# A change to a kernel

A Trainium2 kernel in raw Bass. Each change is traced through the code before it is run; then its result is given, and at the end why.

## The inputs

From the reference program:

~~~python
D_MODEL = 1024
BATCH = 1
SEQ = 256
DEPTH = 1
SSD_HEADS = 16
SSD_HEAD_DIM = 64
SSD_INNER = SSD_HEADS * SSD_HEAD_DIM
SSD_GROUPS = 2
SSD_STATE = 128
SSD_CONV = 4
SSD_CHUNK = 128
CONV_CH = SSD_INNER + 2 * SSD_GROUPS * SSD_STATE
SB_HEADS = 8
SB_HEAD_DIM = 64
SB_INNER = SB_HEADS * SB_HEAD_DIM
SB_BLOCK = 128
N_BRANCH = 2
MEM_LEN = 256
XA_HEADS = 4
XA_HEAD_DIM = 128
XA_INNER = XA_HEADS * XA_HEAD_DIM
N_EXPERTS = 32
TOP_K = 4
D_FF = D_MODEL
SWIGLU_LIMIT = 7.0
SWIGLU_ALPHA = 1.702
MOE_BLOCK = 256
EPS = 1e-6
SPLIT_Z = SSD_INNER
SPLIT_XBC = SPLIT_Z + CONV_CH
SPLIT_DT = SPLIT_XBC + SSD_HEADS
SPLIT_Q = SPLIT_DT + SB_INNER
SPLIT_K = SPLIT_Q + SB_INNER
SPLIT_V = SPLIT_K + SB_INNER
N_IN = SPLIT_V + N_BRANCH * D_MODEL
kernel_name = "hybrid_ssd_stickbreak_moe_block"
~~~

The reference program's inputs, by name, type and shape:

~~~text
x: float32 [1, 256, 1024]
mem: float32 [1, 256, 1024]
g_mix: float32 [1, 1024]
w_in: float32 [1, 1024, 6160]
conv_w: float32 [1, 4, 1536]
conv_b: float32 [1, 1536]
dt_bias: float32 [1, 16]
a_log: float32 [1, 16]
d_skip: float32 [1, 16]
g_ssd: float32 [1, 1024]
w_ssd_out: float32 [1, 1024, 1024]
w_sb_out: float32 [1, 512, 1024]
w_out: float32 [1, 1024, 1024]
g_xattn: float32 [1, 1024]
g_mem: float32 [1, 1024]
w_xq: float32 [1, 1024, 512]
w_xkv: float32 [1, 1024, 1024]
w_xo: float32 [1, 512, 1024]
g_moe: float32 [1, 1024]
w_router: float32 [1, 1024, 32]
b_router: float32 [1, 32]
w_gu: float32 [1, 32, 1024, 2048]
b_gu: float32 [1, 32, 2048]
w_down: float32 [1, 32, 1024, 1024]
b_down: float32 [1, 32, 1024]
g_final: float32 [1024]
~~~

## The kernel

This version passes the check below. Parts that the changes do not touch are left out, as marked.

~~~python
from contextlib import ExitStack
import numpy as np
import concourse.bass as bass
from concourse import mybir
F32 = mybir.dt.float32
F32R = mybir.dt.float32r
BF16 = mybir.dt.bfloat16
U32 = mybir.dt.uint32
I32 = mybir.dt.int32
ALU = mybir.AluOpType
ACT = mybir.ActivationFunctionType
AX = mybir.AxisListType
P = 128
D = 1024
T = 256
TB = T // P
KD = D // P
EPS = 1e-6
H_SSD, PD, NST, GRP = 16, 64, 128, 2
# ... lines 20 to 23 left out
H_XA, DX = 4, 128
NE, TOPK, FF = 32, 4, 1024
# ... lines 26 to 34 left out
SW = 512
SLOTS = 64
GE = 4
BODY = 8
NIT = NE // BODY
NPASS = T // SLOTS
# ... lines 41 to 44 left out
GU_PR = KD // 2
EXP_PR = GU_PR + FF // P // 4
# ... lines 47 to 61 left out
STRIPES = stripes()
# ... lines 63 to 65 left out
CHUNKS = [(n, c) for n, st in enumerate(STRIPES) for c in range(st[3] // 4)]
# ... lines 67 to 69 left out
FRONT_CH = len(CHUNKS)
# ... lines 71 to 74 left out
    before = EMPTIED[:EMPTIED.index(n) + 1]
# ... lines 76 to 104 left out
PAIR_ORDER = [1, X_SLOT // 2, KV_SMALL, halves_pair(FRONT_CH - 3), 0, GATES_XN,
              halves_pair(FRONT_CH - 2), halves_pair(FRONT_CH - 1)]
STEP_PR = BODY * EXP_PR
# ... lines 108 to 110 left out
DN_PR = EXP_PR - GU_PR
SPARE_PR, XCQ_PR = OLD_PAIRS, OLD_PAIRS + 1
MAIN_PR = NE * EXP_PR
def gu_at(n, c):
    return c if n == 0 else n * EXP_PR - DN_PR + c
# ... lines 116 to 122 stand in the diff
    return 16 if m == ONCE else 16 * (turn(m) // PAIRS + 1)
def last_user(m):
    r = turn(m) - PAIRS
    return r if r < ONCE else r + 1
# ... lines 127 to 136 left out
def build(nc, x, mem, g_mix, w_in, conv_w, conv_b, dt_bias, a_log, d_skip, g_ssd, w_ssd_out,
# ... lines 138 to 142 left out
    with ctx:
        def sb(name, shape, dt=F32):
            return ctx.enter_context(nc.sbuf_tensor(name, shape, dt))
        def sem(name):
            return ctx.enter_context(nc.semaphore(name))
        def aligned():
            return -(-nc.sbuf_base // 32) * 32
        aligned_of = {}
        ring_at = aligned()
        ring = sb("ring", [P, RING, CH])
        h_at = aligned()
# ... lines 154 to 168 left out
        xs = sb("xs", [P, TB, D])
# ... lines 170 to 172 left out
        gates_at = aligned()
# ... lines 174 to 178 left out
        scr = sb("scr", [P, 4, 512])
# ... lines 180 to 206 left out
        gateT = sb("gateT", [2 * NE, TB, P])
        cnt_f = sb("cnt_f", [P, 1])
        cnt_i = sb("cnt_i", [P, 1], I32)
        w_dt = nc.alloc_sbuf_tensor_at("w_dt", [P, KD, H_SSD], F32, offset=aligned_of["xs"])
        w_dt_hi, w_dt_lo = (nc.alloc_sbuf_tensor_at(f"w_dt_{part}", [P, KD, H_SSD], F32R,
                                                    offset=aligned_of["junk"] + i * KD * H_SSD * 4)
# ... lines 213 to 217 left out
        o_hi, o_lo = (nc.alloc_sbuf_tensor_at(f"o_{name}", [P, H_XA, T], F32R,
                                              offset=aligned_of["scr"] + i * H_XA * T * 4)
# ... lines 220 to 235 left out
        dfac = scr[:, 0:2, :]
        efac = scr[:, 2:4, :]
        s0 = scr[:, 0:2, :]
        dtT = scr[0:H_SSD, 2, 0:T]
# ... lines 240 to 244 left out
        xqT = kT
        hn2 = gates[:, 0, :].rearrange("p (b d) -> p b d", b=TB)
        prob = gates[:, 0, :].rearrange("p (u m) -> p u m", m=T)
        probT = gates[:, 1, :].rearrange("p (h m t) -> p h m t", h=H_XA, m=TB)
# ... lines 249 to 256 stand in the diff
        ul = xbuf[:, 512:1024]
        sg = xbuf[:, 1024:1536]
        actv = xbuf[:, 1536:2048]
# ... lines 260 to 265 stand in the diff
        hotT = scr[:, 3, 2 * P:4 * P].rearrange("p (b t) -> p b t", b=TB)
        sel = scr[:, 3, 0:GE * SLOTS].rearrange("p (e s) -> p e s", e=GE)
        def pair_rows(t):
            return t[:].rearrange("p b (c q k) -> p b c k q", q=P, k=2)
# ... lines 270 to 287 left out
        ps = ctx.enter_context(nc.psum_tensor("ps", [P, 8, 512], F32))
        x_in, prm_in, dtw_in, mem_in, late_in, moe_in, gf_in = map(
            sem, ("x_in", "prm_in", "dtw_in", "mem_in", "late_in", "moe_in", "gf_in"))
        slot_full = [sem(f"slot_full{i}") for i in range(RING_SPLIT)]
        pair_full = [sem(f"pair_full{i}") for i in range(PAIRS)]
        over_full = [sem(f"over_full{i}") for i in range(OLD_PAIRS)]
        chunk_used = sem("chunk_used")
        consts = sem("consts")
        sq_done = sem("sq_done")
        rstd, mean_sq = sem("rstd"), sem("mean_sq")
        hi_ready, xhi_ready, xlo_ready = sem("hi_ready"), sem("xhi_ready"), sem("xlo_ready")
        lo_ready = {"dve": sem("lo_ready_dve"), "pool": sem("lo_ready_pool")}
        normed, normed_act, sq_dve = sem("normed"), sem("normed_act"), sem("sq_dve")
        tr_done, tr_out = sem("tr_done"), sem("tr_out")
        x_hi, x_hi_dve, x_lo, y_hi, y_lo, m_hi, m_lo, h_hi, h_lo = map(
            sem, ("x_hi", "x_hi_dve", "x_lo", "y_hi", "y_lo", "m_hi", "m_lo", "h_hi", "h_lo"))
        table_in = sem("table_in")
        pt_done, pcol_ready = sem("pt_done"), sem("pcol_ready")
        tap_out, conv_done, silu_done = sem("tap_out"), sem("conv_done"), sem("silu_done")
        stripe_out = {"act": sem("stripe_out_act"), "dve": sem("stripe_out_dve"), "conv": conv_done}
        dt_hi, dt_lo, dt_chan, dt_taken = map(sem, ("dt_hi", "dt_lo", "dt_chan", "dt_taken"))
        dt_proj, dt_raw, dt_exp, dt_log, a_ready, da_ready = map(
            sem, ("dt_proj", "dt_raw", "dt_exp", "dt_log", "a_ready", "da_ready"))
        cs_done, cs_exp, cb_done, cbm_ready = map(sem, ("cs_done", "cs_exp", "cb_done", "cbm_ready"))
        xs_tr, xs_out, xdt_ready = sem("xs_tr"), sem("xs_out"), sem("xdt_ready")
        d_ready, seg_done, e_ready, g_ready, ydiag = map(
            sem, ("d_ready", "seg_done", "e_ready", "g_ready", "ydiag"))
        y_taken = sem("y_taken")
        xw_ready, st_done, st_out, yoff_done, yoff_taken = map(
            sem, ("xw_ready", "st_done", "st_out", "yoff_done", "yoff_taken"))
        silu_z, gate_sig, y_full = sem("silu_z"), sem("gate_sig"), sem("y_full")
        sb_lg, sb_exp, sb_log, sb_sp, sb_acc, sb_min, sb_w, sb_wm, sb_o, sb_out = map(
            sem, ("sb_lg", "sb_exp", "sb_log", "sb_sp", "sb_acc", "sb_min", "sb_w", "sb_wm", "sb_o", "sb_out"))
        xa_lg, xa_max, xa_exp, xa_prob, xa_tr, xa_trout, xa_o, xa_oout, xa_olo = map(
            sem, ("xa_lg", "xa_max", "xa_exp", "xa_prob", "xa_tr", "xa_trout", "xa_o", "xa_oout", "xa_olo"))
        xq_half, xq_out, xa_trout_dve, xo_half, h2_added, h2_act, h2_dve, wr_ready = map(
            sem, ("xq_half", "xq_out", "xa_trout_dve", "xo_half", "h2_added", "h2_act", "h2_dve", "wr_ready"))
        rt_done, rt_max, rt_exp, rt_mask, rk_done, rk_ready, gt_out = map(
            sem, ("rt_done", "rt_max", "rt_exp", "rt_mask", "rk_done", "rk_ready", "gt_out"))
        hot_ready, gathered, gather_out = sem("hot_ready"), sem("gathered"), sem("gather_out")
        gl_ready, gu_read, sg_ready, act_ready = map(
            sem, ("gl_ready", "gu_read", "sg_ready", "act_ready"))
        ht_done, ht_out, at_done, at_out, yb_ready, comb_done, y_done, yb_last, up_ready, \
            gatehot_made, sel_ready = map(
            sem, ("ht_done", "ht_out", "at_done", "at_out", "yb_ready", "comb_done", "y_done",
                  "yb_last", "up_ready", "gatehot_made",
                  "sel_ready"))
# ... lines 335 to 340 stand in the diff
            for k in tiles:
                eng.wait_ge(hi_ready, hi_count(m, k))
                c = slice(k * SW, (k + 1) * SW)
                ops.tensor_tensor(w_lo[:, m % SPLIT, c], ring_slot(m)[:, c], w_hi[:, m % SPLIT, c],
                                  ALU.subtract).then_inc(lo_ready[name], 1)
        def overflow_cond(eng):
            eng.wait_ge(rk_ready, 2)
            return eng.value_load(cnt_i[0:1, 0:1], min_val=0, max_val=T) > SLOTS
        @block.sync
        def _(sp_):
# ... lines 351 to 353 left out
            def fetch_down(w, e, c, full, tail=None):
                src = w_down[0, bass.ds(e, 1), c * 4 * P:(c + 1) * 4 * P, :].rearrange("e (p k) n -> p (e k) n", p=P)
                dst = w.rearrange("p a (k n) -> p (a k) n", k=2)
                if tail is None:
                    sp_.dma_start(dst, src).then_inc(full, 16)
                else:
                    sp_.dma_start(dst[:, 0:2, :], src[:, 0:2, :]).then_inc(full, 16)
                    sp_.dma_start(dst[:, 2:4, :], src[:, 2:4, :]).then_inc(tail, 16)
# ... lines 362 to 367 left out
            for m, (n, c) in enumerate(CHUNKS):
                _, mat, col, _, _, _ = STRIPES[n]
# ... lines 370 to 375 left out
                if m == RING_SPLIT - 1:
                    sp_.dma_start(w_dt[:], w_in[0, :, COL_DT:COL_Q].rearrange("(k p) n -> p k n", p=P)
                                  ).then_inc(dtw_in, 16)
                    for i, vec in enumerate((dt_bias, a_log, d_skip)):
                        sp_.dma_start(head_rows[:, i, :], vec[0].partition_broadcast(P)).then_inc(dtw_in, 16)
                if m == RING_SPLIT + 1:
# ... lines 382 to 385 left out
                    sp_.dma_start(brt[:], b_router[0].partition_broadcast(P)).then_inc(late_in, 16)
# ... lines 387 to 392 left out
                if m == CHUNK_AT[(FIRST["xk"], 1)]:
                    sp_.wait_ge(sb_o, 4)
                    for i in range(4):
                        sp_.dma_start(bgu[quadrant(i), :], b_gu[0, :, i * SW:(i + 1) * SW]).then_inc(moe_in, 16)
                if m == CHUNK_AT[(FIRST["xv"], 0)]:
                    sp_.wait_ge(chunk_used, products_done(FIRST["sb_out"] + 2))
                    fetch_down(pair_home(XCQ_PR), 0, 1, pair_full[XCQ_PR])
            def first_free(q):
# ... lines 401 to 403 left out
                elif PAIR_ORDER[q] == X_SLOT // 2:
                    eng, count = lo_count(LAST_RAW + 2)
                    sp_.wait_ge(lo_ready[eng], count)
                    sp_.wait_ge(chunk_used, products_done(FIRST["xq"]))
                elif PAIR_ORDER[q] == KV_SMALL:
                    sp_.wait_ge(normed, NORMED[TR_MERGED])
                    sp_.wait_ge(xa_lg, H_XA)
                    sp_.wait_ge(chunk_used, products_done(FIRST["xv"]))
                elif PAIR_ORDER[q] == GATES_XN:
                    sp_.wait_ge(xa_o, 2)
                else:
                    sp_.wait_ge(chunk_used, next(m for m in range(FRONT_CH - SPLIT, FRONT_CH)
                                                 if PAIR_ORDER[q] == halves_pair(m)) + 1)
            def pair_free(m):
                if m < OLD_PAIRS:
                    first_free(m)
                elif m == ONCE:
# ... lines 421 to 423 left out
                else:
                    sp_.wait_ge(chunk_used, FRONT_CH + last_user(m) + 1)
            for n in range(NE + 1):
                for c in range(GU_PR):
                    if n < NE:
# ... lines 429 to 436 stand in the diff
                    sp_.dma_start(gfin, g_final.partition_broadcast(P)).then_inc(gf_in, 16)
                for c in range(DN_PR):
                    if n >= 2:
                        m = dn_at(n - 1, c)
# ... lines 441 to 443 left out
            def overflow_pairs(it, g):
                for j in range(BODY):
                    for c in range(EXP_PR):
                        m = j * EXP_PR + c
                        sp_.wait_ge(chunk_used, it * STEP_PR + (FRONT_CH + MAIN_PR + m - OLD_PAIRS + 1))
                        w, full = pair_home(m % OLD_PAIRS), over_full[m % OLD_PAIRS]
                        if c < GU_PR:
                            fetch_gate_up(w, g * BODY + j, c, full)
                        else:
                            fetch_down(w, g * BODY + j, c - GU_PR, full)
            with sp_.If(overflow_cond(sp_)):
                sp_.wait_ge(chunk_used, FRONT_CH + MAIN_PR)
# ... lines 456 to 461 stand in the diff
            sp_.wait_ge(out_sem, 16 * TB)
        @block.gpsimd
        def _(pool):
            def root(name, c0, cols, width, dve_sums=0):
# ... lines 466 to 497 left out
            for i in range(4):
# ... lines 499 to 501 left out
                nc.gpsimd.tensor_copy(identx[quadrant(i), 0:NPASS * NE].rearrange("p (a e) -> p a e", e=NE),
                                      one.unsqueeze(1).broadcast_to([NE, NPASS, NE])).then_inc(consts, 1)
                pool.wait_ge(consts, 5 + 4 + 2 + 2 * i + 1)
                nc.gpsimd.tensor_copy(identx[quadrant(i), NPASS * NE:], one[:, 0:TABW - NPASS * NE]).then_inc(consts, 1)
# ... lines 506 to 508 left out
            root("y", 4, 4, D // GRP)
            low_part(pool, nc.gpsimd, "pool", 23)
            root("mem", 2, 2, D)
            for m in range(24, 38):
                low_part(pool, nc.gpsimd, "pool", m)
            root("h1", 8, 2, D, 2)
# ... lines 515 to 520 stand in the diff
        @block.tensor
        def _(pe):
            mm = nc.tensor.matmul
            xT, memT2, sbT2, oT2 = (xT_hi, xT_lo), (mem_hi, mem_lo), (sb_hi, sb_lo), (o_hi, o_lo)
            def stripe(n, src, parts=(0, 1), tr=None, tiles=None, blocks=range(TB)):
# ... lines 526 to 530 left out
                if tr is not None and parts[0] == 0:
                    pe.wait_ge(xlo_ready, XLO[tr][0])
                for c in parts if kt > 4 else (0,):
                    if tr is not None and c:
# ... lines 535 to 545 left out
            def channel_products(n, src, c, b0, tiles):
# ... lines 547 to 563 left out
                i.then_inc(chunk_used, 1)
            def first_products(c, b0, passes):
# ... lines 566 to 582 left out
                i.then_inc(chunk_used, 1)
# ... lines 584 to 597 left out
            def token_products(n, src, c, b0, tiles, blocks=range(TB)):
# ... lines 599 to 612 left out
                if b == TB - 1:
                    i.then_inc(chunk_used, 1)
# ... lines 615 to 876 left out
            def bias(e):
                for i in range(4):
                    q, half = i // 2, i % 2
                    mm(ps[64 * half:64 * half + 64, 4 + q, :], sel[quadrant(i), e, :], bgu[quadrant(i), :],
                       start=True, stop=False, skip_group_check=True)
            ones_products(WARM[2], 4)
            pe.wait_ge(rt_mask, 2)
            mm(ps[:, 7, 0:NE], u_strict[:], mask[:, 0, :], start=True, stop=True)
            mm(ps[:, 7, NE:2 * NE], ones[:], mask[:, 0, :], start=True, stop=False)
            mm(ps[:, 7, NE:2 * NE], u_strict[:], mask[:, 1, :], start=False, stop=True).then_inc(rk_done, 1)
# ... lines 887 to 897 stand in the diff
                    pe.wait_ge(hot_ready, 1)
# ... lines 899 to 908 stand in the diff
                    for half in range(2):
                        t = mm(ps[quadrant(half), 6, b * P:(b + 1) * P], gate_d[:, b, :], ident[:],
                               start=True, stop=True)
                t.then_inc(rk_done, 1)
            def combine(done=comb_done, each=False):
                for b in range(TB):
                    if b and each:
                        i.then_inc(done, 1)
                    for half in range(2):
                        r = slice(64 * half, 64 * half + 64)
                        i = mm(ps[:, 2 * b + half, :], hotT[r, b, :], yb[r, :], start=False, stop=False,
                               skip_group_check=True)
                i.then_inc(done, 1)
            def down_bias(b):
                for half in range(2):
                    mm(ps[:, 2 * b + half, :], gateT[quadrant(half), b, :], bdn[quadrant(half), :],
                       start=False, stop=False, skip_group_check=True)
            def gate_up(j, homes, with_gathers=False, between=None):
                xg = xgT[j // GE]
                for k in range(KD):
                    if with_gathers and k % 2 == 0:
                        pe.wait_ge(gather_out, k // 2 + 1)
                    if k % 2 == 0:
                        full, count, gu = homes(k // 2)
                        pe.wait_ge(full, count)
                    w = gu[:, k % 2, :]
                    for q in range(2):
                        for half in range(2):
                            i = mm(ps[64 * half:64 * half + 64, 4 + q, :],
                                   xg[:, k, (j % GE) * SLOTS:(j % GE + 1) * SLOTS],
                                   w[:, q * FF + half * 512:q * FF + half * 512 + 512],
                                   start=False, stop=(k == KD - 1), skip_group_check=True)
                    if k % 2:
                        i.then_inc(chunk_used, 1)
                    if with_gathers and k in (1, 3):
# ... lines 944 to 951 stand in the diff
                        w = w.rearrange("p a (k n) -> p (a k) n", k=2)
                    if tail and k == FF // P - 2:
                        pe.wait_ge(tail_full, 16)
                    fh, c = k // 4, k % 4
                    for half in range(2):
                        i = mm(ps[64 * half:64 * half + 64, 6, :], actT[:, c, fh * 64:fh * 64 + 64],
                               w[:, k % 4, half * 512:(half + 1) * 512],
                               start=(k == 0), stop=(k == FF // P - 1), skip_group_check=True)
                    if k % 4 == 3:
                        i.then_inc(chunk_used, 1)
            def main_home(m):
                return main_full(m), pair_filled(m), main_pair(m)
            def turn_hot(j):
                for b in range(TB):
                    i = nc.tensor.transpose(ps[:, 6, b * P:(b + 1) * P],
                                            gatehot[:, b, j % GE].rearrange("p u s -> p (u s)"), ident[:])
                i.then_inc(ht_done, 1)
            def turn_act():
                for c in range(4):
                    i = nc.tensor.transpose(ps[:, 7, c * P:(c + 1) * P], actv[:, c * P:(c + 1) * P], ident[:])
                i.then_inc(at_done, 1)
# ... lines 973 to 980 stand in the diff
                    first_gather(0)
                    first_gather(2)
                elif n % GE == 0:
                    pe.wait_ge(gather_out, n + GE)
# ... lines 985 to 1004 stand in the diff
                    pe.wait_ge(gu_read, n + 1)
                    bias((n + 1) % GE)
                if n == 1:
# ... lines 1008 to 1024 stand in the diff
            def overflow_experts(it):
                def over_home(m):
                    return (over_full[m % OLD_PAIRS],
                            it * (16 * STEP_PR // OLD_PAIRS) + 16 * (m // OLD_PAIRS + 1), pair_home(m % OLD_PAIRS))
                for j in range(BODY):
                    n = it * BODY + (NE + j)
                    if j % GE == 0:
                        pe.wait_ge(gather_out, n + GE)
                    gate_up(j, lambda c: over_home(j * EXP_PR + c))
                    if j % GE == 0:
                        pe.wait_ge(hot_ready, it * 2 + (NIT * 2 + j // GE + 2))
                    gather(2 * (j % GE))
                    pe.wait_ge(yb_ready, n + 1)
                    combine()
                    turn_hot(j)
                    pe.wait_ge(gather_out, n + (GE + 1))
# ... lines 1041 to 1043 left out
                        pe.wait_ge(sel_ready, it * 2 + (NIT * 2 + j // GE + 2))
                    pe.wait_ge(gu_read, n + 1)
                    bias((j + 1) % GE)
                    pe.wait_ge(ht_out, n + 1)
# ... lines 1048 to 1054 stand in the diff
                with pe.Fori(0, NPASS - 1) as p_:
                    with pe.Fori(0, NIT) as g:
                        overflow_experts(p_ * NIT + g)
            pe.wait_ge(yb_last, 1)
            combine(y_done, each=True)
        @block.scalar
        def _(act):
            af = nc.scalar.activation
# ... lines 1063 to 1068 left out
            def squares(src, c0):
# ... lines 1070 to 1072 left out
                af(junk[:, 0:src.shape[1]], src, ACT.Square, accum_out=ss[:, c0:c0 + 1]).then_inc(sq_done, 1)
            split = [0]
            def splits_to(last):
                for m in range(split[0], min(last + 1, FRONT_CH)):
                    if m >= SPLIT:
                        act.wait_ge(chunk_used, m - SPLIT + 1)
                    act.wait_ge(slot_full[slot(m)], filled(m))
                    af(w_hi[:, m % SPLIT, :], ring_slot(m), ACT.Copy).then_inc(hi_ready, 1)
                    split[0] = m + 1
            def normalise(dst, src, c0, rstds):
                act.wait_ge(rstd, rstds)
                af(dst[:, 0], src[:, 0], ACT.Copy, scale=ss[:, c0:c0 + 1]).then_inc(normed_act, 1)
            def empty(n, func=ACT.Copy, scale=1.0, ahead=True):
# ... lines 1086 to 1088 left out
                act.wait_ge(chunk_used, products_done(n))
# ... lines 1090 to 1092 left out
                if layout == "channel":
                    src = src.rearrange("p b (c t) -> p (b c) t", t=T)
                    dst = {"q": qT, "k": kT, "xk": xkT, "xq": xqT}[name][:, 0:4, :]
                else:
                    dst = {"v": lambda: v[:, :, :], "xv": lambda: xv,
                           "z": lambda: z[:, :, i * SW:(i + 1) * SW],
                           "gate": lambda: gates[:, :, i * SW:(i + 1) * SW]}[name]()
                return af(dst, src, func, scale=scale).then_inc(stripe_out["act"], 1)
            act.wait_ge(consts, 4)
            af(rsm[:, 0:4], mhalf[:], ACT.Square).then_inc(table_in, 1)
# ... lines 1103 to 1106 left out
            def first_high(tiles):
                act.wait_ge(slot_full[slot(0)], filled(0))
                for k in tiles:
                    c = slice(k * SW, (k + 1) * SW)
                    af(w_hi[:, 0, c], ring_slot(0)[:, c], ACT.Copy).then_inc(hi_ready, 1)
# ... lines 1112 to 1126 left out
            af(w_dt_hi[:], w_dt[:], ACT.Copy).then_inc(dt_hi, 1)
            act.wait_ge(pcol_ready, 1)
            for n in range(3):
                splits_to(products_done(n) + SPLIT - 2)
                act.wait_ge(chunk_used, products_done(n))
# ... lines 1132 to 1138 left out
            af(dtT, ps[0:H_SSD, 4, 0:T], ACT.Copy).then_inc(dt_taken, 1)
            splits_to(CHUNK_AT[(FIRST["v"], 0)])
            act.wait_ge(dt_raw, 2)
            af(dt4[:, 2], dt4[:, 1], ACT.Exp, scale=-1.0).then_inc(dt_exp, 1)
            act.wait_ge(dt_exp, 1)
            af(dt4[:, 3], dt4[:, 2], ACT.Ln, bias=1.0).then_inc(dt_log, 1)
            af(head_rows[:, 1, :], head_rows[:, 1, :], ACT.Exp).then_inc(a_ready, 1)
            for n in range(3):
                act.wait_ge(conv_done, 4 * n + 4)
                af(xcT[:, 4 * n:4 * n + 4, :], xcT[:, 4 * n:4 * n + 4, :], ACT.Silu).then_inc(silu_done, 1)
# ... lines 1149 to 1151 left out
            af(dt4[:, 6:8].rearrange("p a b h -> p (a b h)"), ps[:, 4, 32:96], ACT.Exp).then_inc(cs_exp, 1)
            def xs_copy(half):
                act.wait_ge(xs_tr, half + 1)
                for b in range(TB):
                    af(xs[:, b, half * 512:(half + 1) * 512], ps[:, 6 + b, :], ACT.Copy).then_inc(xs_out, 1)
# ... lines 1157 to 1160 left out
            af(btok[:].rearrange("p g n -> p (g n)"), ps[:, 4, 0:GRP * NST], ACT.Copy).then_inc(xs_out, 1)
            empty(FIRST["v"], ahead=False)
            def seg_exp(j):
# ... lines 1164 to 1166 left out
                af(efac[:, j % 2, :], ps[:, 6 + j % 2, :], ACT.Exp).then_inc(e_ready, 1)
# ... lines 1168 to 1179 left out
            af(s0, ps[:, 6:8, :], ACT.Copy).then_inc(st_out, 1)
            splits_to(19)
            empty(FIRST["gate"])
            def sb_softplus(pair):
                for i in pair:
# ... lines 1185 to 1190 left out
                    af(sp[i % 2], ps[:, 4 + 2 * (i % 2):6 + 2 * (i % 2), 0:SBC], ACT.Abs).then_inc(act_step, 1)
                count[0] += 2
                act.wait_ge(act_step, count[0])
                for i in pair:
                    af(sp[i % 2], sp[i % 2], ACT.Exp, scale=-1.0).then_inc(act_step, 1)
                count[0] += 2
                act.wait_ge(act_step, count[0])
                for i in pair:
                    af(sp[i % 2], sp[i % 2], ACT.Ln, bias=1.0).then_inc(sb_log, 1)
            def sb_weights(i):
                act.wait_ge(sb_min, i + 1)
                af(wsb[i % 2], wsb[i % 2], ACT.Exp).then_inc(sb_w, 1)
# ... lines 1203 to 1205 left out
            af(z, z, ACT.Silu).then_inc(silu_z, 1)
# ... lines 1207 to 1226 left out
            for half in range(2):
                af(gates[:, half, :], gates[:, half, :], ACT.Sigmoid).then_inc(gate_sig, 1)
# ... lines 1229 to 1231 left out
            for half in range(2):
                for b in range(TB):
                    act.wait_ge(tr_done, 4 * TR_MERGED + 2 * half + b + 1)
                    af(xT_hi[:, 4 * half:4 * half + 4, b * P:(b + 1) * P],
                       ps[:, 4 + 2 * b + half, :].rearrange("p (k t) -> p k t", k=4),
                       ACT.Copy).then_inc(xhi_ready, 1)
# ... lines 1238 to 1251 left out
            act.wait_ge(chunk_used, products_done(n))
# ... lines 1253 to 1261 left out
            for hd in range(2, H_XA):
                act.wait_ge(xa_tr, hd + 1)
                af(probT[:, hd].rearrange("p m t -> p (m t)"), ps[:, 4 + hd, :], ACT.Copy).then_inc(xa_trout, 1)
            for i in range(2):
                act.wait_ge(xa_o, i + 1)
                af(o_hi[:, 2 * i:2 * i + 2, :].rearrange("p h t -> p (h t)"), ps[:, 4 + i, :],
                   ACT.Copy).then_inc(xa_oout, 1)
            def h2_copy(half, bank):
                act.wait_ge(tr_done, 4 * TR_H2 + 2 * half + 1)
                af(nT[:, 4 * half:4 * half + 4, 0:P], ps[:, bank, :].rearrange("p (k t) -> p k t", k=4),
                   ACT.Copy).then_inc(h2_act, 1)
# ... lines 1273 to 1280 left out
            for b in range(TB):
                af(paired(hn2)[:, b], pair_rows(h)[:, b], ACT.Copy, scale=ss[:, 10 + b:11 + b]).then_inc(normed_act, 1)
            for b in range(TB):
                af(ps[:, 2 * b:2 * b + 2, :].rearrange("p a d -> p (a d)"), h[:, b], ACT.Copy).then_inc(seeded, 1)
            act.wait_ge(rt_max, 1)
# ... lines 1286 to 1293 stand in the diff
            def take_hot(n):
                act.wait_ge(ht_done, n + 1)
                af(hotT.rearrange("p b t -> p (b t)"), ps[:, 6, 0:2 * P], ACT.Copy).then_inc(ht_out, 1)
            def take_act(n):
                act.wait_ge(at_done, n + 1)
# ... lines 1299 to 1304 stand in the diff
                with act.Fori(1, NPASS) as p_:
                    with act.Fori(0, NIT) as g:
                        for j in range(BODY):
                            n = (p_ * NIT + g) * BODY + j
# ... lines 1309 to 1315 left out
        def _(dve):
# ... lines 1317 to 1338 left out
            def low_tiles(lo, hi, gain, quarters, high, ready, first=0):
                for j in quarters:
                    dve.wait_ge(high, 2 * (j - first) + 2)
                    for k in (2 * j, 2 * j + 1):
                        V.scalar_tensor_tensor(out=lo[:, k, :], in0=ps[:, K_BANK[j], k % 2 * T:(k % 2 + 1) * T],
                                               scalar=gain[:, k:k + 1], in1=hi[:, k, :], op0=ALU.mult,
                                               op1=ALU.subtract).then_inc(ready, 1)
# ... lines 1346 to 1370 left out
            V.tensor_tensor(w_dt_lo[:], w_dt[:], w_dt_hi[:], ALU.subtract).then_inc(dt_lo, 1)
# ... lines 1372 to 1410 left out
            V.tensor_tensor(cbm[:], ps[:, 5, :].rearrange("p (c l) -> p c l", c=4),
                            u_incl.unsqueeze(1).broadcast_to([P, 4, P]), ALU.mult).then_inc(cbm_ready, 1)
# ... lines 1413 to 1480 left out
            def sb_take(i):
                dve.wait_ge(sb_o, i + 1)
                step(V.tensor_copy(sb_hi[:, i, :], ps[:, 4 + 2 * (i % 2), 0:T]))
                V.tensor_tensor(sb_lo[:, i, :], ps[:, 4 + 2 * (i % 2), 0:T], sb_hi[:, i, :],
                                ALU.subtract).then_inc(sb_out, 1)
# ... lines 1486 to 1490 left out
            V.tensor_tensor(xs[:], xs[:], z, ALU.mult).then_inc(y_full, 1)
# ... lines 1492 to 1516 left out
            for n in range(2):
                c = slice(n * SW, (n + 1) * SW)
                s = FIRST["ssd_out"] + 2 * n
                dve.wait_ge(chunk_used, products_done(s))
# ... lines 1521 to 1523 left out
                dve.wait_ge(chunk_used, products_done(s))
                V.tensor_tensor(scr2[:], ps[:, 2 * (s % 2):2 * (s % 2) + 2, :],
                                gates[:, :, D + n * SW:D + (n + 1) * SW], ALU.mult).then_inc(stripe_out["dve"], 1)
# ... lines 1527 to 1532 left out
            for half in range(2):
                for b in range(TB):
                    dve.wait_ge(xhi_ready, 2 * half + b + 1)
                    k, t = slice(4 * half, 4 * half + 4), slice(b * P, (b + 1) * P)
                    V.tensor_tensor(xT_lo[:, k, t], ps[:, 4 + 2 * b + half, :].rearrange("p (k t) -> p k t", k=4),
                                    xT_hi[:, k, t], ALU.subtract).then_inc(xlo_ready, 1)
            def add_stripe(name, n):
                s = FIRST[name] + n
                hc = h[:, :, n * SW:(n + 1) * SW]
                dve.wait_ge(chunk_used, products_done(s))
# ... lines 1543 to 1567 left out
            for i in range(2):
                dve.wait_ge(xa_oout, i + 1)
                V.tensor_tensor(o_lo[:, 2 * i:2 * i + 2, :].rearrange("p h t -> p (h t)"), ps[:, 4 + i, :],
                                o_hi[:, 2 * i:2 * i + 2, :].rearrange("p h t -> p (h t)"),
                                ALU.subtract).then_inc(xa_olo, 1)
# ... lines 1573 to 1577 left out
            def h2_copy(half, bank):
                dve.wait_ge(tr_done, 4 * TR_H2 + 2 * half + 2)
                V.tensor_copy(nT[:, 4 * half:4 * half + 4, P:2 * P],
                              ps[:, bank, :].rearrange("p (k t) -> p k t", k=4)).then_inc(h2_dve, 1)
            def next_sel(col):
                V.tensor_copy(sel, identx[:, bass.ds(col, GE)].unsqueeze(2)
                              .broadcast_to([P, GE, SLOTS])).then_inc(sel_ready, 1)
# ... lines 1585 to 1587 left out
            dve.wait_ge(chunk_used, products_done(n))
# ... lines 1589 to 1594 left out
            for b in range(TB):
# ... lines 1596 to 1601 left out
                step(V.tensor_tensor(oh4[:, b], iota_e[:].unsqueeze(1).broadcast_to([P, TOPK, NE]),
                                     idxf[:, b].unsqueeze(2).broadcast_to([P, TOPK, NE]), ALU.is_equal))
                V.tensor_reduce(mask[:, b], oh4[:, b].rearrange("p j e -> p e j"), AX.X, ALU.add).then_inc(rt_mask, 1)
            V.tensor_scalar(rsm[:, 0:TB], top8[:, :, 0], -1.0, None, ALU.mult).then_inc(rt_max, 1)
            dve.wait_ge(rt_mask, 2)
            dve.wait_ge(rk_done, 1)
            r0 = rankx[:, :, 0:NE]
# ... lines 1609 to 1617 stand in the diff
                        i.then_inc(ins_sem, 1)
            def take_gathered(buf, k0, bank=7):
# ... lines 1620 to 1626 stand in the diff
            step(V.tensor_tensor(ohg, oh4, g4[:].unsqueeze(3).broadcast_to([P, TB, TOPK, NE]), ALU.mult))
            V.tensor_reduce(gate_d[:], ohg.rearrange("p b j e -> p b e j"), AX.X, ALU.add).then_inc(rt_mask, 1)
            dve.wait_ge(rt_mask, 3)
            step(V.memset(rankx[:, :, NPASS * NE:], -1.0))
            step(V.memset(gatex[:, :, NPASS * NE:], 0.0))
            for p_ in range(NPASS):
                c = slice(p_ * NE, (p_ + 1) * NE)
                if p_:
# ... lines 1635 to 1648 stand in the diff
                dve.wait_ge(gathered, n + GE)
                dve.wait_ge(gatehot_made, gr + 1)
                next_onehot(gr * GE + GE, hot_ready)
            def activations(n, used):
                dve.wait_ge(chunk_used, used)
# ... lines 1654 to 1663 left out
            def take_down(used, combined):
                dve.wait_ge(chunk_used, used)
                if combined is not None:
                    dve.wait_ge(comb_done, combined)
                return V.tensor_copy(yb, ps[:, 6, :])
            for n in range(NE):
# ... lines 1670 to 1695 stand in the diff
                    take_down(it * STEP_PR + (FRONT_CH + MAIN_PR + j * EXP_PR), n - 1).then_inc(yb_ready, 1)
                    if j % GE == 0:
                        selections(it * 2 + (NIT * 2 + j // GE), n)
                    activations(n, it * STEP_PR + (FRONT_CH + MAIN_PR + j * EXP_PR + GU_PR))
                    dve.wait_ge(gathered, n + GE + 1)
                    take_gathered(xgT[1 - j // GE], 2 * (j % GE))
# ... lines 1702 to 1714 stand in the diff
            for b in range(TB):
                dve.wait_ge(rstd, 6 + b)
                V.scalar_tensor_tensor(out=xn[:, b, :], in0=whole[b], scalar=ss[:, 12 + b:13 + b], in1=gfin,
                                       op0=ALU.mult, op1=ALU.mult).then_inc(out_ready, 1)
_INS = ["x", "mem", "g_mix", "w_in", "conv_w", "conv_b", "dt_bias", "a_log", "d_skip", "g_ssd", "w_ssd_out",
        "w_sb_out", "w_out", "g_xattn", "g_mem", "w_xq", "w_xkv", "w_xo", "g_moe", "w_router", "b_router",
        "w_gu", "b_gu", "w_down", "b_down", "g_final"]
# ... lines 1722 to 1734 left out
~~~

## The check

Each version is built for the chip and then run in the instruction-level simulator with its race detector on. The run must end, and the outputs must be finite and agree with the reference within bounds. A version can fail by a data race, a semaphore race, a deadlock, NaN or inf, wrong values, a read of memory that it has not written, or a refusal by the build. The simulator fills memory that was never written with NaN and refuses most reads of bytes that still belong to an earlier tile.

## Change 1, to the kernel above

~~~diff
--- before.py
+++ after.py
@@ -116,7 +116,10 @@
 def dn_at(n, c):
     return (n + 1) * EXP_PR - DN_PR + GU_PR + c if n < NE - 1 else MAIN_PR - DN_PR + c
 ONCE = PAIRS
-GATHERED_IN = {n: (4 * (n - 2), 4 * (n - 2) + 2) if n in (2, 3) else (2 * (n % GE),) for n in range(2, NE - 1)}
+GATHERED_IN = {3: (0, 2, 4, 6), **{n: (2 * (n % GE),) for n in range(GE, NE - GE)}}
+GATHERS_BY = {n: GE + sum(len(GATHERED_IN.get(i, ())) for i in range(n + 1)) for n in range(NE)}
+TURNED_IN = 6
+BIASED_IN = (30, 31)
 def turn(m):
     return m if m < ONCE else m - 1
 def pair_filled(m):
@@ -249,8 +252,10 @@
         rankx, gatex = (junk_t[:, i * TB * TABW:(i + 1) * TB * TABW].rearrange("p (b e) -> p b e", b=TB)
                         for i in range(2))
         bgu = front_tri[:].rearrange("p a b -> p (a b)")
-        bdn = h[:, 0, 0:SW]
-        gfin = h[:, 1, :]
+        hn_hi = nc.alloc_sbuf_tensor_at("hn_hi", [P, TB, D], F32R, offset=h_at)
+        hn_lo = nc.alloc_sbuf_tensor_at("hn_lo", [P, TB, D], F32R, offset=gates_at)
+        bdn = xs[:, 0, 0:SW]
+        gfin = xs[:, 1, :]
         xgT = [xs[:].rearrange("p b d -> p (b d)").rearrange("p (k s) -> p k s", k=KD),
                nT]
         gl = xbuf[:, 0:512]
@@ -260,6 +265,7 @@
         actT = xbuf[:, 2048:2560].rearrange("p (c s) -> p c s", c=4)
         yb = xbuf[:, 2560:3072]
         onehot = scr[:, 0, :].rearrange("p (b e s) -> p b e s", b=TB, e=GE)
+        onehot_r = nc.alloc_sbuf_tensor_at("onehot_r", [P, TB, GE, SLOTS], F32R, offset=aligned_of["scr"])
         gatehot = scr[:, 1:3, :].rearrange("p b (e u s) -> p b e u s", e=GE, u=2)
         oh4 = scr[:, 2, 0:TB * TOPK * NE].rearrange("p (b j e) -> p b j e", b=TB, j=TOPK)
         ohg = xbuf[:, 2048:2048 + TB * TOPK * NE].rearrange("p (b j e) -> p b j e", b=TB, j=TOPK)
@@ -335,6 +341,7 @@
         dve_step, act_step = sem("dve_step"), sem("act_step")
         out_sem, out_ready = sem("out_sem"), sem("out_ready")
         tail_full, seeded, bdn_in, once_in = sem("tail_full"), sem("seeded"), sem("bdn_in"), sem("once_in")
+        hn_hi_ready, hn_lo_ready = sem("hn_hi_ready"), sem("hn_lo_ready")
         block = ctx.enter_context(nc.Block())
         def low_part(eng, ops, name, m, tiles=range(KT)):
             eng.wait_ge(slot_full[slot(m)], filled(m))
@@ -429,8 +436,8 @@
                         m = gu_at(n, c)
                         pair_free(m)
                         fetch_gate_up(main_pair(m), n, c, main_full(m))
-                if n == 4:
-                    sp_.wait_ge(chunk_used, FRONT_CH + ONCE + 1)
+                if n == NE - 2:
+                    sp_.wait_ge(chunk_used, FRONT_CH + gu_at(NE - GE - 1, GU_PR))
                     for half in range(2):
                         sp_.dma_start(bdn[quadrant(half), :], b_down[0, :, half * SW:(half + 1) * SW]
                                       ).then_inc(bdn_in, 16)
@@ -456,6 +463,9 @@
                 with sp_.Fori(0, NPASS - 1) as p_:
                     with sp_.Fori(0, NIT) as g:
                         overflow_pairs(p_ * NIT + g, g)
+                sp_.wait_ge(gather_out, NPASS * NE + GE)
+                sp_.wait_ge(chunk_used, FRONT_CH + NPASS * NE * EXP_PR)
+                sp_.dma_start(gfin, g_final.partition_broadcast(P)).then_inc(gf_in, 16)
             for b in range(TB):
                 sp_.wait_ge(out_ready, b + 1)
                 sp_.dma_start(out[0, b * P:(b + 1) * P, :], xn[:, b, :]).then_inc(out_sem, 16)
@@ -515,6 +525,8 @@
             for m in range(38, FRONT_CH):
                 low_part(pool, nc.gpsimd, "pool", m)
             root("h2", 10, 2, D)
+            pool.wait_ge(hn_hi_ready, 1)
+            nc.gpsimd.tensor_tensor(hn_lo[:], hn2, hn_hi[:], ALU.subtract).then_inc(hn_lo_ready, 1)
             root("final0", 12, 1, D)
             root("final1", 13, 1, D)
         N_CONST = 5 + 4 + 2 + 4 * 2
@@ -887,11 +899,13 @@
             pe.wait_ge(moe_in, 64)
             pe.wait_ge(sel_ready, 1)
             bias(0)
-            def gather(k0, bank=7):
+            def gather(k0):
                 for k in range(2):
+                    c = slice((k0 + k) * P, (k0 + k + 1) * P)
                     for b in range(TB):
-                        i = mm(ps[:, bank, k * T:(k + 1) * T], hn2[:, b, (k0 + k) * P:(k0 + k + 1) * P],
-                               onehot[:, b, :, :].rearrange("p e s -> p (e s)"), start=(b == 0), stop=(b == 1))
+                        hot = onehot_r[:, b, :, :].rearrange("p e s -> p (e s)")
+                        mm(ps[:, 7, k * T:(k + 1) * T], hn_hi[:, b, c], hot, start=(b == 0), stop=False)
+                        i = mm(ps[:, 7, k * T:(k + 1) * T], hn_lo[:, b, c], hot, start=False, stop=(b == 1))
                 i.then_inc(gathered, 1)
             def first_gather(k0):
                 if k0 == 0:
@@ -899,10 +913,14 @@
                     pe.wait_ge(normed_act, 3)
                 elif k0 > 2:
                     pe.wait_ge(gather_out, k0 // 2 - 1)
-                gather(k0, 7 - k0 // 2 % 2)
+                bank = 7 - k0 // 2 % 2
+                for k in range(2):
+                    for b in range(TB):
+                        i = mm(ps[:, bank, k * T:(k + 1) * T], hn2[:, b, (k0 + k) * P:(k0 + k + 1) * P],
+                               onehot[:, b, :, :].rearrange("p e s -> p (e s)"), start=(b == 0), stop=(b == 1))
+                i.then_inc(gathered, 1)
             def turn_gates():
                 pe.wait_ge(rt_mask, 3)
-                pe.wait_ge(gather_out, 4)
                 mm(ps[:, 6, T:T + NE], ones[:], mask[:, 0, :], start=True, stop=False)
                 mm(ps[:, 6, T:T + NE], ones[:], mask[:, 1, :], start=False, stop=True).then_inc(rk_done, 1)
                 for b in range(TB):
@@ -944,8 +962,10 @@
                         first_gather(k + 3)
                     if between is not None and k == 3:
                         between()
-            def down(homes, tail=False):
+            def down(homes, tail=False, between=None):
                 for k in range(FF // P):
+                    if between is not None and k == 4:
+                        between()
                     if k % 4 == 0:
                         full, count, w = homes(k // 4)
                         pe.wait_ge(full, count)
@@ -973,8 +993,6 @@
             def turn_first():
                 pe.wait_ge(act_ready, 1)
                 turn_act()
-                pe.wait_ge(gt_out, 1)
-                pe.wait_ge(rk_ready, 1)
                 turn_hot(0)
             for n in range(NE):
                 if n == 0:
@@ -985,20 +1003,28 @@
                 gate_up(n % BODY, lambda c, n=n: main_home(gu_at(n, c)), with_gathers=n == 0,
                         between=turn_first if n == 1 else None)
                 if n == 0:
-                    turn_gates()
                     pe.wait_ge(gu_read, 1)
                     bias(1)
                     continue
                 pe.wait_ge(at_out, n)
-                if n == 2 or n > 2 and n % GE == 0:
-                    pe.wait_ge(hot_ready, max(n // GE, 0) + 2)
-                if 2 <= n < NE - 1:
-                    gather(GATHERED_IN[n][0])
+                ks = GATHERED_IN.get(n, ())
+                if n == GE - 1 or ks and n % GE == 0:
+                    pe.wait_ge(hot_ready, n // GE + 2)
+                if n == GE - 1:
+                    pe.wait_ge(hn_lo_ready, 1)
+                if ks:
+                    gather(ks[0])
                 pe.wait_ge(ht_out, n)
-                down(lambda c, n=n: main_home(dn_at(n - 1, c)))
-                if n in (4, 5):
+                def second_gather():
+                    pe.wait_ge(gather_out, GATHERS_BY[n - 1] + 1)
+                    gather(ks[1])
+                down(lambda c, n=n: main_home(dn_at(n - 1, c)), between=second_gather if len(ks) > 1 else None)
+                if len(ks) > 2:
+                    pe.wait_ge(gather_out, GATHERS_BY[n - 1] + 2)
+                    gather(ks[2])
+                if n in BIASED_IN:
                     pe.wait_ge(bdn_in, 32)
-                    down_bias(n - 4)
+                    down_bias(n - BIASED_IN[0])
                 if n < NE - 1:
                     if n % GE == GE - 1:
                         pe.wait_ge(sel_ready, n // GE + 2)
@@ -1008,17 +1034,19 @@
                     pe.wait_ge(seeded, TB)
                 pe.wait_ge(yb_ready, n + 1)
                 combine()
-                if n in (2, 3):
-                    pe.wait_ge(gather_out, 2 * n + 1)
-                    gather(GATHERED_IN[n][1])
-                    turn_hot(n)
-                    pe.wait_ge(gather_out, 2 * n + 2)
-                elif 4 <= n < NE - 1:
-                    pe.wait_ge(gather_out, n + GE + 1)
+                if len(ks) > 3:
+                    pe.wait_ge(gather_out, GATHERS_BY[n - 1] + 3)
+                    gather(ks[3])
+                if n == TURNED_IN:
+                    turn_gates()
+                if ks:
+                    pe.wait_ge(gather_out, GATHERS_BY[n])
                 pe.wait_ge(act_ready, n + 1)
                 turn_act()
-                if n not in (2, 3):
-                    turn_hot(n)
+                if n == TURNED_IN:
+                    pe.wait_ge(gt_out, 1)
+                    pe.wait_ge(rk_ready, 1)
+                turn_hot(n)
             pe.wait_ge(ht_out, NE)
             pe.wait_ge(at_out, NE)
             down(lambda c: main_home(dn_at(NE - 1, c)), tail=True)
@@ -1048,7 +1076,11 @@
                     pe.wait_ge(at_out, n + 1)
                     down(lambda c: over_home(j * EXP_PR + GU_PR + c))
             with pe.If(overflow_cond(pe)):
-                gather(2 * (GE - 1))
+                pe.wait_ge(hot_ready, NE // GE + 1)
+                for j in range(GE):
+                    if j:
+                        pe.wait_ge(gather_out, NE + j)
+                    gather(2 * j)
                 pe.wait_ge(sel_ready, NIT * 2 + 1)
                 pe.wait_ge(gu_read, NE)
                 bias(0)
@@ -1286,8 +1318,6 @@
             for b in range(TB):
                 af(g4[:, b, :], top8[:, b, 0:TOPK], ACT.Exp, bias=rsm[:, b:b + 1],
                    accum_out=rsm[:, 2 + b:3 + b]).then_inc(rt_exp, 1)
-            act.wait_ge(rk_done, 3)
-            af(gateT[:].rearrange("p b t -> p (b t)"), ps[0:2 * NE, 6, 0:T], ACT.Copy).then_inc(gt_out, 1)
             def gate(n):
                 act.wait_ge(gl_ready, n + 1)
                 af(sg, gl, ACT.Sigmoid, scale=ALPHA).then_inc(sg_ready, 1)
@@ -1299,6 +1329,13 @@
                 af(actT.rearrange("p c s -> p (c s)"), ps[:, 7, :], ACT.Copy).then_inc(at_out, 1)
             for n in range(NE):
                 gate(n)
+                if n == 2:
+                    act.wait_ge(chunk_used, FRONT_CH + ONCE + 1)
+                    act.wait_ge(gathered, GE)
+                    af(hn_hi[:], hn2, ACT.Copy).then_inc(hn_hi_ready, 1)
+                if n == TURNED_IN:
+                    act.wait_ge(rk_done, 3)
+                    af(gateT[:].rearrange("p b t -> p (b t)"), ps[0:2 * NE, 6, 0:T], ACT.Copy).then_inc(gt_out, 1)
                 take_act(n)
                 take_hot(n)
             with act.If(overflow_cond(act)):
@@ -1609,9 +1646,9 @@
             step(V.scalar_tensor_tensor(out=r0, in0=ps[:, 7, 0:TB * NE].rearrange("p (b e) -> p b e", b=TB),
                                         scalar=1.0, in1=mask[:], op0=ALU.add, op1=ALU.mult))
             iota_b = iota_s[:].unsqueeze(1).broadcast_to([P, GE, SLOTS])
-            def next_onehot(col, ins_sem):
+            def next_onehot(col, ins_sem, dst=onehot_r):
                 for b in range(TB):
-                    i = V.tensor_tensor(onehot[:, b], iota_b,
+                    i = V.tensor_tensor(dst[:, b], iota_b,
                                         rankx[:, b, bass.ds(col, GE)].unsqueeze(2).broadcast_to([P, GE, SLOTS]),
                                         ALU.is_equal)
                     if b == TB - 1:
@@ -1620,7 +1657,12 @@
                 g = gmoe[:, k0:k0 + 2].unsqueeze(2).broadcast_to([P, 2, T])
                 V.tensor_tensor(buf[:, k0:k0 + 2, :], ps[:, bank, :].rearrange("p (k s) -> p k s", k=2), g,
                                 ALU.mult).then_inc(gather_out, 1)
-            next_onehot(0, hot_ready)
+            next_onehot(0, hot_ready, onehot)
+            def first_taken(k0):
+                dve.wait_ge(gathered, k0 // 2 + 1)
+                take_gathered(xgT[0], k0, 7 - k0 // 2 % 2)
+            first_taken(0)
+            first_taken(2)
             dve.wait_ge(rt_exp, 2)
             step(V.reciprocal(rsm[:, 4:4 + TB], rsm[:, 2:2 + TB]))
             step(V.tensor_tensor(g4[:], g4[:], rsm[:, 4:4 + TB].unsqueeze(2).broadcast_to([P, TB, TOPK]), ALU.mult))
@@ -1635,14 +1677,13 @@
                     step(V.tensor_scalar(rankx[:, :, c], r0, -float(SLOTS * p_), None, ALU.add))
                 step(V.tensor_copy(gatex[:, :, c], gate_d[:]))
             V.memset(yb, 0.0).then_inc(yb_ready, 1)
-            for k0 in range(0, KD, 2):
-                dve.wait_ge(gathered, k0 // 2 + 1)
-                take_gathered(xgT[0], k0, 7 - k0 // 2 % 2)
-            def selections(gr, n):
+            first_taken(4)
+            first_taken(6)
+            def selections(gr, n, hot=onehot_r):
                 dve.wait_ge(hot_ready, gr + 1)
                 for b in range(TB):
                     i = V.tensor_tensor(gatehot[:, b],
-                                        onehot[:, b].unsqueeze(2).broadcast_to([P, GE, 2, SLOTS]),
+                                        hot[:, b].unsqueeze(2).broadcast_to([P, GE, 2, SLOTS]),
                                         gatex[:, b, bass.ds(gr * GE, GE)].unsqueeze(2).unsqueeze(2)
                                         .broadcast_to([P, GE, 2, SLOTS]), ALU.mult)
                 i.then_inc(gatehot_made, 1)
@@ -1670,26 +1711,23 @@
                 if n % GE == 0:
                     if n > 0:
                         dve.wait_ge(ht_done, n)
-                    selections(n // GE, n)
+                    selections(n // GE, n, onehot if n == 0 else onehot_r)
                 activations(n, FRONT_CH + gu_at(n, GU_PR))
-                if n == 0:
+                for i, k0 in enumerate(GATHERED_IN.get(n, ())[:3]):
+                    dve.wait_ge(gathered, GATHERS_BY[n - 1] + i + 1)
+                    take_gathered(xgT[1 - n // GE % 2], k0)
+                if n % GE == GE - 1:
+                    next_sel(n + 1)
+                if n > 0:
+                    take_down(FRONT_CH + dn_at(n - 1, DN_PR), n - 1 if n > 1 else None).then_inc(yb_ready, 1)
+                for k0 in GATHERED_IN.get(n, ())[3:]:
+                    dve.wait_ge(gathered, GATHERS_BY[n])
+                    take_gathered(xgT[1 - n // GE % 2], k0)
+                if n == TURNED_IN:
                     dve.wait_ge(rk_done, 2)
                     V.tensor_reduce(cnt_f[:], ps[:, 6, T:T + NE], AX.X, ALU.max).then_inc(rk_ready, 1)
                     dve.wait_ge(rk_ready, 1)
                     V.tensor_copy(cnt_i[:], cnt_f[:]).then_inc(rk_ready, 1)
-                elif n in (2, 3):
-                    dve.wait_ge(gathered, 2 * n + 1)
-                    take_gathered(xgT[1], GATHERED_IN[n][0])
-                elif 4 <= n < NE - 1:
-                    dve.wait_ge(gathered, n + GE + 1)
-                    take_gathered(xgT[1 - n // GE % 2], GATHERED_IN[n][0])
-                if n % GE == GE - 1:
-                    next_sel(n + 1)
-                if n > 0:
-                    take_down(FRONT_CH + dn_at(n - 1, DN_PR), n - 1 if n > 1 else None).then_inc(yb_ready, 1)
-                if n in (2, 3):
-                    dve.wait_ge(gathered, 2 * n + 2)
-                    take_gathered(xgT[1], GATHERED_IN[n][1])
             def overflow_experts(it):
                 for j in range(BODY):
                     n = it * BODY + (NE + j)
@@ -1702,13 +1740,16 @@
                     if j % GE == GE - 1:
                         next_sel((it * 2 + (NIT * 2 + j // GE + 1)) * GE)
             with dve.If(overflow_cond(dve)):
-                dve.wait_ge(gathered, NE + GE)
-                take_gathered(xgT[0], 2 * (GE - 1))
+                dve.wait_ge(gf_in, 16)
+                for j in range(GE):
+                    dve.wait_ge(gathered, NE + j + 1)
+                    take_gathered(xgT[0], 2 * j)
                 with dve.Fori(0, NPASS - 1) as p_:
                     with dve.Fori(0, NIT) as g:
                         overflow_experts(p_ * NIT + g)
                 dve.wait_ge(chunk_used, FRONT_CH + NPASS * NE * EXP_PR)
                 dve.wait_ge(comb_done, NPASS * NE - 1)
+                dve.wait_ge(gf_in, 32)
             take_down(FRONT_CH + NE * EXP_PR, NE - 1).then_inc(yb_last, 1)
             whole = [ps[:, 2 * b:2 * b + 2, :].rearrange("p a d -> p (a d)") for b in range(TB)]
             dve.wait_ge(gf_in, 16)
~~~

### Trace

1. The hunks, in order.
 - Schedule: `GATHERED_IN` becomes {3: (0,2,4,6), 4..27: one each}. `GATHERS_BY`, `TURNED_IN = 6` and `BIASED_IN = (30, 31)` are new.
 - Buffers: `hn_hi` at `h_at`, `hn_lo` at `gates_at`. `bdn` and `gfin` move from `h` to `xs`. `onehot_r` lies over `scr[:, 0]`.
 - Semaphores: `hn_hi_ready`, `hn_lo_ready`.
 - Sync: `bdn`/`gfin` loads at n = 30; `gfin` reloaded after overflow.
 - Pool: `hn_lo = hn2 - hn_hi`.
 - PE: `gather` in F32R hi/lo on bank 7; `first_gather` keeps F32; `turn_gates` (bank 6, `rk_done`) moves from n = 0 to n = 6; `down` takes `between`; four gathers at n = 3; overflow gathers 4.
 - ACT: `gateT` copy moves to n = 6; `hn_hi` made at n = 2.
 - DVE: first takes split; `onehot_r` for later groups; `cnt` reduce moves to n = 6; overflow takes 4.

2. Counts. `GATHERS_BY[2]` = 4, [3] = 8, [4] = 9, [27] = 32, and 32 up to n = 31. PE's `pe.wait_ge(gather_out, n + GE)` asks 8 at n = 4, 12 at n = 8 and 32 at n = 28; these equal [3], [7] and [27]. `selections` asks `gathered` of 4, 8, ..., 32 at n = 0, 4, ..., 28, which match. Overflow adds 4, giving 36 = NE + GE, then 96 more: 132 = `NPASS * NE + GE`. All agree.

3. Trip n = 3. PE waits `at_out` 3, `hot_ready` 2 and `hn_lo_ready` 1, then issues gather(0) on bank 7. Inside `down` at k = 4 it waits `gather_out` 5; then 6 for gather(4); after `combine`, 7 for gather(6); then 8. DVE takes `gathered` 5, 6, 7, then `next_sel(4)`, `take_down`, then 8. Can it deadlock? `take_down` needs down(2), which finishes before gather(4) is issued, and PE reaches `yb_ready` 4 with only that outstanding. It cannot. Bank 7 is rewritten only after each `gather_out`, and `turn_act` follows `GATHERS_BY[3]` = 8.

4. `hot_ready`: 1 at the start, 2 after selections(0), 3 after selections(1). PE waits 2 at n = 3 and 3 at n = 4. The last selections (n = 28) gives 9, which overflow's `NE // GE + 1` asks for. `onehot_r` replaces F32 `onehot` only after `dve.wait_ge(gathered, n + GE)` and `gatehot_made`, so neither reader is overtaken.

5. `hn_hi` over `h`. ACT's `act.wait_ge(chunk_used, FRONT_CH + ONCE + 1)` is the same guard the old `bdn` load used for these bytes. The seeds from `h` were read earlier on ACT itself, and PE waits `seeded` at n = 1, before the chunk that this guard counts. `hn_lo` has 2048 floats at `gates_at`, the bytes of `gates[:, 0, :]`, so it overwrites `hn2` in place. Its F32 readers are the four first gathers; `act.wait_ge(gathered, GE)` precedes `hn_hi`, and Pool waits `hn_hi_ready`. PE waits `hn_lo_ready` before the first split gather. Pool touches SBUF only, so it is legal. Both F32R operands are written under F32R names.

6. `bdn` and `gfin` in `xs`. Group 6 (n = 24..27) is the last main user of `xgT[0]`. The sync wait is `gu_at(27, 4)` = 162 - 2 + 4 = 164 chunks, which is gate_up(27) finished. n = 24..27 gather into `xgT[1]`, and 28..31 gather nothing. PE waits `bdn_in` 32 before `down_bias`. In overflow, DVE waits `gf_in` 16 before overwriting, sync reloads after `gather_out` 132 and the last chunk, and DVE waits 32. The first increment has been waited for before the second DMA exists, so no mixing occurs.

7. n = 0 and n = 1. `turn_gates` lost `gather_out` 4, but gate_up(0) itself waits `gather_out` up to `k // 2 + 1` = 4. The waits on `gt_out` and `rk_ready` left `turn_first`; bank 6 now holds only first gathers by then, already taken. `act_ready` 1 follows `selections` on DVE, so `gatehot` is complete.

8. n = 6, bank 6. PE waits `yb_ready` 7, so `take_down` has read bank 6, then `combine()` and `turn_gates()`. It writes `ps[:, 6, T:T + NE]`, and the second of these matmuls carries `.then_inc(rk_done, 1)`, making 2. With no further wait it issues four matmuls into `ps[quadrant(half), 6, b * P:(b + 1) * P]`: the same bank, columns 0..255. Only the last makes `rk_done` 3.

9. DVE at n = 6 has issued `take_down` and stands at `dve.wait_ge(rk_done, 2)`. It then reads `ps[:, 6, T:T + NE]` on all partitions. Is this read ordered with the four gate matmuls? The wait is for 2, not 3. PE waits for nothing between the increments; its `rk_ready` wait stands after `turn_gates`. Columns are disjoint, but the Trainium skill states that a TensorE write and a VectorE access to one bank × quadrant collide even at disjoint columns, and that guarding must go by bank, not address.

10. Did the earlier order close it elsewhere? Before the change ACT did `act.wait_ge(rk_done, 3)` and the `gateT` copy ahead of `gate(0)`. The increment of `sg_ready` therefore came after 3, and DVE's reduce stood after `activations(0)`. That body is left out, but the sigmoid's consumer has to wait on `sg_ready`, so the reduce came after all the gate matmuls. In the new code ACT waits for 3 after `gate(6)`, and `activations(6)` precedes `yb_ready`, hence precedes `turn_gates`. The indirect order is gone.

11. Overlap in time: DVE is idle at the wait, while PE has four fp32 matmuls of 128 columns queued right after the increment. The read starts while quadrants 0 and 1 of bank 6 are being written. ACT's read `ps[0:2 * NE, 6, 0:T]` after `rk_done` 3 is likewise unordered with the DVE reduce; the Trainium skill counts two engines' reads of one bank as a collision too.

12. Later use of bank 6: `turn_hot(6)` waits `gt_out` 1 and `rk_ready` 1, which closes that side. `gateT` is read at n = 30, long after. The remaining waits show no cycle: `gate(6)` precedes ACT's wait for 3, and `take_act(5)` precedes down(5).

13. Weighing: counts, aliases and reloads close. The one open place is bank 6 at n = 6, where the moved block lost the order that ACT's early wait gave it. Values would likely stay right in memory because the columns differ, so the expected failure is an unordered bank access between PE and DVE. The residual doubt is whether the detector judges by bank or only by bytes. The forecast is a data race.

Verdict before the run: it fails with a data race (chance of passing: 30 in 100).

### Result

The version failed with a data race.

~~~text
PsumBankConflict: PSUM bank conflict (core 0): DVE READ(ps) and the earlier PE WRITE(ps) both use PSUM bank 6, partitions 0-31, and nothing orders them: the earlier instruction is PE instruction #2167 and engine DVE is only synchronized with PE instructions through #2164.
Prior Instruction I-4039 :  PE Matmult out=[dt.float32@ps_set+3200:[[4096, 32], [1, 128]]] in=[dt.float32@ident_set:[[128, 128], [1, 128]], dt.float32@gate_d_set+32:[[64, 128], [1, 32]]] start_tensor_calc=True stop_tensor_calc=True tile_size=(128, 32) tile_position=(0, 0) 
Current Instruction I-8133 : DVE TensorReduce wait:S[rk_done]>=2 out=[dt.float32@cnt_f_set:[[1, 128], [1, 1]]] in=[dt.float32@ps_set+3328:[[4096, 128], [1, 32]]] op=AluOpType.max axis=AxisListType.X  update:S[rk_ready]++1
~~~

## Trying a fix

Steps 9 to 11 found this fault: the DVE TensorReduce waits only `rk_done` >= 2, so PE #2167, a gate matmul into bank 6, stays unordered. A repair needs count 3, and `gt_out` 1 to keep ACT's copy of the same bank apart from the reduce.

~~~diff
--- before.py
+++ after.py
@@ -1725,5 +1725,6 @@
                     take_gathered(xgT[1 - n // GE % 2], k0)
                 if n == TURNED_IN:
-                    dve.wait_ge(rk_done, 2)
+                    dve.wait_ge(rk_done, 3)
+                    dve.wait_ge(gt_out, 1)
                     V.tensor_reduce(cnt_f[:], ps[:, 6, T:T + NE], AX.X, ALU.max).then_inc(rk_ready, 1)
                     dve.wait_ge(rk_ready, 1)
~~~

Count 3 puts the reduce after all gate matmuls, and `gt_out` 1 puts it after ACT's read; `turn_hot(6)` already waits for both readers. No cycle arises: ACT's copy needs `gate(6)`, whose inputs DVE gives earlier, and `turn_gates()`, which needs only `yb_ready` 7, raised before the new waits. The remaining risk is a later fault that this one hid, in the `xs` loads at n = 30 or the overflow path. Chance of passing: 84 in 100.

The patched version passed the check.

The pass confirms that the order at bank 6 closes the fault and that the `xs` loads at n = 30 hid no other in this run. Nothing printed shows whether the run's inputs took the overflow path, so the pass does not settle that path; the version was not run on a chip. The patch cures. `rk_done` 3 is redundant beside `gt_out` 1, since ACT waits for 3 first. Raising DVE's count to 3 and having ACT wait `rk_ready` 1 before the copy would be another place. The forecast's "which needs only `yb_ready` 7" is false: `turn_gates` also waits `rt_mask` 3, and PE has waited `gu_read` 7 before it. That DVE feeds `gate(6)` earlier rests on left-out lines of `activations`.

## Why change 1 failed

The Trainium skill's page on PSUM gives the rule: guard by bank × quadrant, not by address, reads against reads included. The wait for 2 was in the first kernel too; there ACT's wait for 3 and its copy stood before `gate(0)`, and the reduce followed `activations(0)`, so likely the `sg_ready` chain ordered it. On a chip such an overlap raises `PSUM_COLLISION`, and readers mostly get wrong data, here the count that decides overflow (not run).

The trace in hindsight. The forecast was right. Steps 8 to 10 decided it: the count of 2, the four matmuls after it, and the lost ACT order. Step 10 rests on the left-out body of `activations`, as it says. Step 13 is false in "Values would likely stay right in memory because the columns differ": the Trainium skill's page on PSUM says that a colliding read mostly returns wrong data, disjoint columns included. Its doubt, by bank or by bytes, is settled: the checker judges by bank and partitions. The second hazard, ACT's read against DVE's in step 11, was reported by no run; in the patched version `gt_out` orders the two.

To carry over. When a block that writes one PSUM bank in several increments is moved along with its readers, check that every two accesses from different engines to one bank and quadrant, two reads included, are ordered one way or the other, directly or through another engine, and list which other engine's wait ordered them before the move.
